# A change to a kernel

A Trainium2 kernel in raw Bass. Each change is traced through the code before it is run; then its result is given, and at the end why.

## The inputs

From the reference program:

~~~python
D_MODEL = 1024
BATCH = 1
SEQ = 256
DEPTH = 2
N_MIXERS = 2
N_CONV_LAYERS = (DEPTH + 1) // 2
N_ATTN_LAYERS = DEPTH // 2
D_FF = 2816
CONV_WIDTH = 3
HEAD_DIM = 64
N_HEADS = D_MODEL // HEAD_DIM
DILATION_GROUPS = ((128, 1), (512, 4), (2048, 16))
N_GROUPS = len(DILATION_GROUPS)
BLOCK = 128
N_BUCKETS = 32
MAX_EXACT = N_BUCKETS // 2
MAX_DISTANCE = 2048
RMS_EPS = 1e-6
NEG_INF = -1e30
DEPTH_2 = 1
RET_HEADS = 4
RET_DK = 128
RET_DV = D_MODEL // RET_HEADS
GDN_HEADS = 4
GDN_DK = 128
GDN_DV = D_MODEL // GDN_HEADS
CHUNK = 64
CONV_K = 4
N_GROUPS_2 = 4
EXPERTS_PER_GROUP = 4
TOP_K = 2
D_FF_EXPERT = 512
ROPE_BASE = 10000.0
NORM_EPS = 1e-6
L2_EPS = 1e-6
N_MOD = 6
RET_QK = RET_HEADS * RET_DK
RET_V = RET_HEADS * RET_DV
GDN_QK = GDN_HEADS * GDN_DK
GDN_V = GDN_HEADS * GDN_DV
IN_WIDTHS = (RET_QK, RET_QK, RET_V, RET_V, GDN_QK, GDN_QK, GDN_V, GDN_V, GDN_HEADS, GDN_HEADS, D_MODEL, D_MODEL)
D_IN = sum(IN_WIDTHS)
F32 = jnp.float32
_drawn_inputs = setup_inputs
def setup_inputs(seed=0):
    out = dict(first_inputs(seed))
    for name, value in second_inputs(seed + 1).items():
        if name != "x":
            out[name + "_2"] = value
    return out
def setup_inputs(seed=0):
    import zlib
    import numpy as np
    out = dict(_drawn_inputs(seed))
    spreads = {}
    factors = {'attn_q_gain': 7.848,
     'attn_k_gain': 7.566,
     'mod_b_2': 4.138,
     'norm_mix_w_2': 8.0,
     'gdn_a_log_2': 4.455,
     'gdn_dt_bias_2': 3.543,
     'gdn_norm_w_2': 8.0,
     'norm_ffn_w_2': 8.0,
     'b_group_2': 8.0,
     'b_router_2': 33.427}
    for name, (base, spread) in spreads.items():
        noise = np.random.default_rng([zlib.crc32(name.encode()), seed]).standard_normal(out[name].shape)
        drawn = base * np.exp(spread * noise) if base else spread * noise
        out[name] = jnp.asarray(drawn.astype(out[name].dtype))
    for name, factor in factors.items():
        out[name] = (out[name] * factor).astype(out[name].dtype)
    return out
~~~

## The kernel

This version passes the check below. Parts that the changes do not touch are left out, as marked.

~~~python
from contextlib import ExitStack
import numpy as np
import concourse.bass as bass
from concourse import mybir
F32 = mybir.dt.float32
F32R = mybir.dt.float32r
ALU = mybir.AluOpType
ACT = mybir.ActivationFunctionType
AX_X = mybir.AxisListType.X
P = 128
T = 256
TT = T // P
D = 1024
KT = D // P
# ... lines 15 to 17 left out
EXPERTS, D_EXP = 16, 512
# ... lines 19 to 31 left out
SPLIT = 3
# ... lines 33 to 36 left out
for _name, _n in (("ffn0", U_FFN), ("conv", U_CONV), ("conv_out", U_OUT), ("ffn1", U_FFN), ("ffn2", U_FFN),
                  ("att", U_ATT), ("att_out", U_OUT), ("ffn3", U_FFN), ("mix", U_MIX), ("mix_out", U_OUT),
                  ("moe", 3 * N_MOE)):
# ... lines 40 to 43 left out
for _name, _n in (("ffn1", 16), ("mix", 16), ("ffn2", 16), ("conv", 24), ("nmix2", 8), ("nffn2", 8), ("c", 8),
                  ("qgain", 3), ("kgain", 3)):
# ... lines 46 to 48 left out
for _name, _n in (("modb", 48), ("taps", 64)):
# ... lines 50 to 62 left out
def build(nc, a, out):
    with ExitStack() as ctx:
# ... lines 65 to 82 left out
        AT, COUNTER = {}, {}
# ... lines 84 to 88 left out
        def S(name):
            name = COUNTER.get(name, name)
            if name not in sems:
                sems[name] = ctx.enter_context(nc.semaphore(name))
            return sems[name]
        def sb(name, shape, dt=F32, scope=ctx):
            return scope.enter_context(nc.sbuf_tensor(name, shape, dt))
# ... lines 96 to 101 left out
        with ExitStack() as sc:
            e_hi = [sb(f"e_hi{i}", [P, 4, P], F32R, sc) for i in range(2)]
            e_lo = [sb(f"e_lo{i}", [P, 4, P], F32R, sc) for i in range(2)]
            hid0_hi, hid0_lo = sb("hid0_hi", [P, 4, T], F32R, sc), sb("hid0_lo", [P, 4, T], F32R, sc)
# ... lines 106 to 108 left out
        ps = ctx.enter_context(nc.psum_tensor("ps", [P, 8, 512], F32))
        GU = [(0, 1), (2, 3)]
        ACC = [4, 5, 6, 7]
        moe_rows = nc.dram_tensor("expert_rows", (2 * T, D), F32, kind="Internal")
# ... lines 113 to 118 left out
            m["prod"] = [sb(f"{tag}_prod{i}", [P, 512], F32, sc) for i in range(2)]
# ... lines 120 to 210 left out
        with ExitStack() as sc:
            xg1_hi, xg1_lo = sb("xg1_hi", [P, KT, T], F32R, sc), sb("xg1_lo", [P, KT, T], F32R, sc)
            with ExitStack() as s2:
                xtok_hi, xtok_lo = sb("xtok_hi", [P, TT, D], F32R, s2), sb("xtok_lo", [P, TT, D], F32R, s2)
# ... lines 215 to 222 stand in the diff
                rw_hi, rw_lo = sb("rw_hi", [P, KT, 20], F32R, s2), sb("rw_lo", [P, KT, 20], F32R, s2)
            ysb_all = sb("ysb", [P, TT, D], F32, sc)
            ysb = [ysb_all[:, i, :] for i in range(2)]
# ... lines 226 to 228 left out
            slot_no = sb("slot_no", [P, T], F32, sc)
            moe_cols = sb("moe_cols", [P, 24], F32, sc)
# ... lines 231 to 235 left out
            key, place = sb("key", [P, 15], F32, sc), sb("place", [P, 15], F32, sc)
            order = sb("order", [P, 15], mybir.dt.int32, sc)
            table, perm = sb("table", [P, 15, 15], F32, sc), sb("perm", [P, 15, 15], F32, sc)
            slot_of, place2, weight2 = (sb(f"by_rank{i}", [P, TT, 15], F32, sc) for i in range(3))
            slot_info = sb("slot_info", [P, TT, 15, 4], F32R, sc)
            winfo, dinfo, weight = (sb(f"by_block{i}", [P, 18], F32, sc) for i in range(3))
            dest = sb("dest", [P, 18], mybir.dt.uint32, sc)
# ... lines 243 to 248 left out
        ident = sb("ident", [P, P])
# ... lines 250 to 281 left out
        def round_ahead(act, first, units=(0, 1)):
# ... lines 283 to 285 left out
        def split_ahead(dve, first, units=(0, 1)):
# ... lines 287 to 289 left out
        def round_unit(act, u, it=None, per=0):
# ... lines 291 to 296 left out
            nc.scalar.activation(hi[u % SPLIT][:, :], raw[raw_slot(u)][:, :], ACT.Copy).then_inc(S("hi_ready"), 1)
        def split_unit(dve, u, it=None, per=0):
# ... lines 299 to 301 left out
            nc.vector.tensor_tensor(lo[u % SPLIT][:, :], raw[raw_slot(u)][:, :], hi[u % SPLIT][:, :].bitcast(F32),
                                    ALU.subtract).then_inc(S("lo_ready"), 1)
# ... lines 304 to 310 left out
        def product(dst, w_hi, w_lo, x_hi, x_lo, start, stop):
            nc.tensor.matmul(dst, w_hi, x_hi, start=start, stop=False, skip_group_check=True)
            nc.tensor.matmul(dst, w_hi, x_lo, start=False, stop=False, skip_group_check=True)
            return nc.tensor.matmul(dst, w_lo, x_hi, start=False, stop=stop, skip_group_check=True)
        def out_unit(pe, u, o_hi, o_lo, k0, first, last, it=None, per=0, between=None):
            pe_wait_unit(pe, u, it, per)
            w_hi = hi[u % SPLIT][:, :].rearrange("p (k n) -> p k n", k=2)
            w_lo = lo[u % SPLIT][:, :].rearrange("p (k n) -> p k n", k=2)
            order = [(k, t) for t in range(TT) for k in range(2)] if last else [(k, t) for k in range(2) for t in range(TT)]
            for step, (k, t) in enumerate(order):
                for n in range(2):
                    if between and (step, n) in between:
                        between[step, n]()
                    ts, ns = slice(t * P, t * P + P), slice(n * 512, n * 512 + 512)
# ... lines 325 to 329 left out
        def tok_unit(pe, u, half, banks, fresh=None, it=None, per=0, between=None):
            pe_wait_unit(pe, u, it, per)
            w_hi = hi[u % SPLIT][:, :].rearrange("p (k n) -> p k n", k=4)
            w_lo = lo[u % SPLIT][:, :].rearrange("p (k n) -> p k n", k=4)
            by_tile = fresh is not None
            for t, k in [(t, k) for t in range(TT) for k in range(4)] if by_tile else [(t, k) for k in range(4) for t in range(TT)]:
                kk, ts = 4 * half + k, slice(t * P, t * P + P)
                if between and (t, k) == (0, 2):
                    between()
                if by_tile and k % 2 == 0:
                    wait_tile_pair(pe, fresh, t, kk // 2)
# ... lines 341 to 350 left out
        def feat_unit(pe, u, bank, turn=None):
            pe_wait_unit(pe, u)
            w_hi = hi[u % SPLIT][:, :].rearrange("p (k n) -> p k n", k=KT)
            w_lo = lo[u % SPLIT][:, :].rearrange("p (k n) -> p k n", k=KT)
# ... lines 355 to 391 left out
        TILE_PARTS = [(half, t) for half in range(2) for t in range(TT)]
# ... lines 393 to 407 left out
        def tiles_act(act, n, gain, next_unit, ahead):
            for i, (half, t) in enumerate(TILE_PARTS):
                ts = slice(t * P, t * P + P)
# ... lines 411 to 421 left out
        def tile_dve(dve, n, half, t, gain):
            i, ts = TILE_PARTS.index((half, t)), slice(t * P, t * P + P)
# ... lines 424 to 449 left out
        def turn_pe(pe, n, src, ready, counts):
            for t in range(TT):
                pe.wait_ge(S(ready), AT.get(ready, 0) + counts[t])
# ... lines 453 to 467 left out
        def turn_dve(dve, n, pairs=range(0, KT, 2)):
            for k in pairs:
# ... lines 470 to 472 left out
                nc.vector.tensor_tensor(xT_lo[:, k:k + 2, :], val[:, k:k + 2, :], xT_hi[:, k:k + 2, :].bitcast(F32),
                                        ALU.subtract).then_inc(S("xT_ready"), 1)
# ... lines 475 to 493 left out
        def ffn_sp(sp, f, w_in, w_out, mod_src=None, mod_ring=None, mod_n=0):
# ... lines 495 to 512 left out
            def step(i, it):
# ... lines 514 to 517 left out
                if f.mod is not None and it is not None:
# ... lines 519 to 522 left out
                    for v in range(2):
                        sp.dma_start(mod_ring[b][:, :, v * 256:v * 256 + 256],
                                     src[:, :, bass.ds(it * 256 + vec[v] * D, 256)]).then_inc(S(f"mod_loaded{b}"), 16)
# ... lines 526 to 555 left out
        def ffn_dve(dve, f, mod_ring=None, mod_part=None, mod_acc=None, mod_n=0, beside_second=None):
            m = f.mem
            def modulation(i, it):
                b = i - f.peel
                dve.wait_ge(S(f"mod_loaded{b}"), it * 32 + (mod_n * 128 + 32))
                for k in range(4):
                    kk = 4 * b + k
# ... lines 563 to 591 left out
                    ins = nc.vector.scalar_tensor_tensor(m["prod"][b][:, c], ps[:, GU[b][t], 256:512], rstd[:, t:t + 1], m["silu"][b][:, c],
                                                         ALU.mult, ALU.mult)
# ... lines 594 to 606 left out
        def ffn_pe(pe, f, then=None, after_first=None):
# ... lines 608 to 623 left out
                        last = nc.tensor.transpose(ps[:, GU[b][0], k * T + t * P:k * T + t * P + P], m["prod"][b][:, c:c + P], ident[:, :])
# ... lines 625 to 1273 left out
        def level_ty_pe(pe, lv):
# ... lines 1275 to 1277 left out
            for t in range(TT):
# ... lines 1279 to 1284 left out
                else:
                    heads(lambda hd, c: nc.tensor.matmul(ps[:, 6 + t, c], ybuf[:, t, hd, :], invT[:, t, hd, :], start=True, stop=True,
                                                         skip_group_check=True)).then_inc(S("gd_ty"), 1)
        INV_DONE = LEVELS - 1
        def gdn_w_pe(pe):
            pe.wait_ge(S("gd_upd1"), INV_DONE)
            pe.wait_ge(S("gd_kg"), 2)
            heads(lambda hd, c: nc.tensor.matmul(ps[:, 4, c], gqk[:, 1, 1, hd, :], invT[:, 1, hd, :], start=True, stop=True,
                                                 skip_group_check=True)).then_inc(S("gd_w"), 1)
        def gdn_u_pe(pe):
# ... lines 1295 to 1297 left out
            for t in range(TT):
                for hd in range(RH):
                    ins = nc.tensor.matmul(wide(4 + 2 * t + hd // 2, hd), invT[:, t, hd, :], gv[:, t, hd, :], start=True, stop=True,
                                           skip_group_check=True)
                ins.then_inc(S("gd_u"), 1)
        def gdn_state_pe(pe):
            pe.wait_ge(S("gd_u_copy0"), AT["gd_u_copy0"] + 2)
            for hd in range(RH):
                ins = nc.tensor.matmul(wide(4 + hd // 2, hd), gqk[:, 0, 1, hd, :], u_sb[0][:, hd, :], start=True, stop=True,
                                       skip_group_check=True)
# ... lines 1308 to 1310 left out
            for hd in range(RH):
                ins = nc.tensor.matmul(wide(6 + hd // 2, hd), dec[:, 0, hd, :], u_sb[0][:, hd, :], start=True, stop=True,
                                       skip_group_check=True)
# ... lines 1314 to 1338 left out
        def ret_scores_pe(pe, hp):
# ... lines 1340 to 1343 left out
            for i in range(2):
                q, k = qrT[:, 0, 2 * hp + i, :], qrT[:, 1, 2 * hp + i, :]
                nc.tensor.matmul(ps[:, 2 + i, 0:T], k[:, 0:P], q, start=True, stop=True, skip_group_check=True)
                nc.tensor.matmul(ps[:, 2 + i, T:T + P], k[:, P:T], q[:, P:T], start=True, stop=True,
                                 skip_group_check=True).then_inc(S(f"ret_score{hp}"), 1)
# ... lines 1349 to 1566 left out
        def merged_hi_act(act, hf):
            if hf:
                wait_used(act, mix_u(N_HALF - 1))
            for b in range(2):
                act.wait_ge(S("mo_turned"), 2 * hf + b + 1)
                nc.scalar.activation(xT_hi[:, 4 * hf + 2 * b:4 * hf + 2 * b + 2, :].rearrange("p k t -> p (k t)"), ps[:, 2 + b, :],
                                     ACT.Copy).then_inc(S("mo_hi"), 1)
        def mix_proj_dve(dve):
# ... lines 1575 to 1591 left out
            for m in range(8):
                split_unit(dve, U0["mix"] + m)
                if m == 3:
                    dve.wait_ge(S("wab_hi"), 1)
                    nc.vector.tensor_tensor(wab_lo[:, :, :], wab[:, :, :], wab_hi[:, :, :].bitcast(F32), ALU.subtract).then_inc(S("wab_lo"), 1)
# ... lines 1597 to 1673 left out
            def then(ins):
                steps[0] += 1
                ins.then_inc(S("gd_small"), 1)
                dve.wait_ge(S("gd_small"), AT["gd_small"] + steps[0])
# ... lines 1678 to 1700 left out
        def gdn_l2_dve(dve):
# ... lines 1702 to 1716 left out
            nc.vector.tensor_tensor(row(GLD, 4), row(GL, 4), row(GC, 4), ALU.subtract).then_inc(S("gd_gld"), 1)
            for t in range(TT):
                dve.wait_ge(S("gd_gb"), AT["gd_gb"] + t + 1)
                for hd in range(RH):
                    i = t * RH + hd
                    nc.vector.tensor_scalar(dec[:, t, hd, :], ps[:, 4 + t, hd * P:hd * P + P], sm[:, GC, i:i + 1], 0.0,
                                            ALU.subtract, ALU.max).then_inc(S("gd_rel"), 1)
# ... lines 1724 to 1782 left out
        def rope_dve(dve, x, c):
# ... lines 1784 to 1795 left out
            nc.vector.tensor_tensor(dst[:, :, :, c, :].rearrange("p t h d -> p (t h) d"),
                                    rtmp[:, 0, :, :, :].rearrange("p t h d -> p (t h) d"),
                                    rtmp[:, 1, :, :, :].rearrange("p t h d -> p (t h) d"),
                                    ALU.add if c else ALU.subtract).then_inc(S("rope_done"), 1)
# ... lines 1800 to 1809 left out
        def gdn_vnew_dve(dve):
            dve.wait_ge(S("gd_u_copy1"), AT["gd_u_copy1"] + 2)
            dve.wait_ge(S("gd_ws"), AT["gd_ws"] + 1)
            for b in range(2):
                nc.vector.tensor_tensor(flat(vnew[:, 2 * b:2 * b + 2, :]), flat(u_sb[1][:, 2 * b:2 * b + 2, :]), ps[:, 4 + b, :],
                                        ALU.subtract).then_inc(S("gd_vnew"), 1)
# ... lines 1816 to 1845 left out
        def merged_lo_dve(dve, hf):
            for b in range(2):
                ks = slice(4 * hf + 2 * b, 4 * hf + 2 * b + 2)
                dve.wait_ge(S("mo_hi"), 2 * hf + b + 1)
                nc.vector.tensor_tensor(xT_lo[:, ks, :].rearrange("p k t -> p (k t)"), ps[:, 2 + b, :],
                                        xT_hi[:, ks, :].rearrange("p k t -> p (k t)").bitcast(F32), ALU.subtract).then_inc(S("mo_lo"), 1)
        DOUBLE = {1: 0, 6: 1, 11: 2}
        N_POS = EXPERTS
        SINGLES = [n for n in range(1, N_POS) if n not in DOUBLE]
        RANK = {n: DOUBLE[n] if n in DOUBLE else len(DOUBLE) + SINGLES.index(n) for n in range(1, N_POS)}
        BLOCKS, GUU, DNU, N_BLOCKS = {}, {}, {}, 0
        for _n in range(N_POS):
            BLOCKS[_n] = (N_BLOCKS, N_BLOCKS + 1) if _n == 0 or _n in DOUBLE else (N_BLOCKS,)
            N_BLOCKS += len(BLOCKS[_n])
        _u = U0["moe"]
        for _n in range(N_POS):
            GUU[_n] = _u
            _u += 4
            if _n >= 2:
                DNU[_n - 1] = (_u, _u + 1)
                _u += 2
# ... lines 1867 to 1886 stand in the diff
            return 2 * (b % 2)
        def y_bank(b):
            return 2 if b in ODD else 4
        Y_ORDER = []
        for _n in range(1, LAST):
            Y_ORDER += sorted(BLOCKS[_n], reverse=True)
        ODD = [BLOCKS[_n][1] for _n in DOUBLE]
        def wait_y_copied(pe, b):
            pe.wait_ge(S("y_copied"), 2 * Y_ORDER.index(b) + 2)
# ... lines 1896 to 1912 left out
        def zero_pool(pool):
# ... lines 1914 to 1916 left out
            for i in range(2 * TT):
                pool.dma_start(moe_rows.ap()[i * P:i * P + P, :], zero[:, :]).then_inc(S("rows_zeroed"), 16)
        def moe_pool(pool):
            pool.wait_ge(S("h_ready"), 28)
            for dst, src in ((strict[:, :], a["strict"]), (slot_no[:, :], a["slot_no"]), (moe_cols[:, :], a["moe_cols"])):
                pool.dma_start(dst, src).then_inc(S("moe_const"), 16)
            pool.dma_start(now[:, :], a["norm_out_w"].rearrange("(o n) -> o n", o=1).to_broadcast([P, D])).then_inc(S("now_loaded"), 16)
# ... lines 1924 to 1941 stand in the diff
            down = a["w_down"].rearrange("o g e (k p) n -> p (o g e) k n", p=P)
            expert = {0: None}
            def pick_expert(src, n, ks):
                if n == 0:
                    return src[:, 0, ks, :]
                return src[:, bass.ds(expert[n], 1), ks, :].rearrange("p e k f -> p (e k) f")
            def load_in(n, i):
                u, ks = GUU[n] + i, slice(2 * i, 2 * i + 2)
# ... lines 1950 to 1971 left out
            for c in range(2):
                for t in range(TT):
                    r = (c * TT + t) * P
                    sp.dma_start(y_back[:, t, c, :], moe_rows.ap()[r:r + P, :]).then_inc(S(f"y_loaded{t}"), 16)
        def router_act(act):
            act.wait_ge(S("router_const"), 80)
            nc.scalar.activation(rw_hi[:, :, :], rw[:, :, :], ACT.Copy).then_inc(S("rw_hi"), 1)
        def moe_act(act):
# ... lines 1980 to 1986 left out
            for t in range(TT):
                act.wait_ge(S("x_turned"), AT["x_turned"] + t + 1)
                for c in range(2):
                    nc.scalar.activation(xtok_hi[:, t, c * 512:c * 512 + 512], ps[:, 4 + 2 * t + c, :], ACT.Copy).then_inc(S("xtok_hi"), 1)
            round_unit(act, GUU[1])
            def gathered(m, f):
                if f % 2 == 0:
                    act.wait_ge(S("fill_hi_mm"), fill_no(m, f))
                    nc.scalar.activation(xg_hi(m)[:, f:f + 2, :].rearrange("p k s -> p (k s)"), ps[:, fill_bank(m, f), :],
                                         ACT.Copy).then_inc(S("fill_hi"), 1)
            def silu(n, *blocks):
                for b in blocks or BLOCKS[n]:
# ... lines 1999 to 2008 stand in the diff
                    act.wait_ge(S("y_odd"), ODD.index(b) + 1)
                else:
                    wait_used(act, DNU[[n for n in BLOCKS if b in BLOCKS[n]][0]][1])
# ... lines 2012 to 2018 stand in the diff
            gathered(0, 6)
            silu(0, 0)
            silu(0, 1)
            round_unit(act, GUU[1] + 1)
            for n in range(1, N_POS):
                for i in range(4):
                    u = GUU[n] + i
                    if n == 1 and i < 2:
                        continue
                    for m, f in FILLED_IN.get(u - 3, ()):
# ... lines 2029 to 2048 left out
                    if n >= 3 and i == 3 and n - 1 in DOUBLE:
                        inner_hi(BLOCKS[n - 1][1])
                if n >= 2:
                    for i in range(2):
                        u = DNU[n - 1][i]
                        for m, f in FILLED_IN.get(u - 3, ()):
                            gathered(m, f)
                        round_unit(act, u)
                        if n == 2 and i == 0:
# ... lines 2058 to 2064 stand in the diff
            inner_hi(BLOCKS[LAST][0])
            round_unit(act, DNU[LAST][1])
            y_copy(BLOCKS[LAST - 1][0])
# ... lines 2068 to 2074 stand in the diff
            nc.vector.tensor_tensor(rw_lo[:, :, :], rw[:, :, :], rw_hi[:, :, :].bitcast(F32), ALU.subtract).then_inc(S("rw_lo"), 1)
        def moe_dve(dve):
            u0 = U0["moe"]
            steps = [0]
            def then(ins):
                steps[0] += 1
                ins.then_inc(S("rt_step"), 1)
                dve.wait_ge(S("rt_step"), steps[0])
# ... lines 2083 to 2092 left out
            nc.vector.tensor_tensor(R2("gx", 4), R2("gl", 4), bc(R("gm", 1), 4), ALU.subtract).then_inc(S("rt_gx"), 1)
# ... lines 2094 to 2103 left out
            nc.vector.tensor_tensor(R2("sx", 4), R2("sm", 4), bc(R("m3", 1), 4), ALU.subtract).then_inc(S("rt_sx"), 1)
# ... lines 2105 to 2126 left out
                then(nc.vector.tensor_scalar(R2("dest", 4)[:, t, :], R2("pr", 4)[:, t, :], moe_cols[:, 16 + t:17 + t], None, ALU.mult))
# ... lines 2128 to 2149 left out
            for t in range(TT):
                permuted(t, 3, slot_of).then_inc(S("slot_ready"), 1)
                dve.wait_ge(S("slot_ready"), AT["slot_ready"] + t + 1)
            split_unit(dve, u0 + 3)
            for t in range(TT):
                for c in range(2):
                    dve.wait_ge(S("xtok_hi"), AT["xtok_hi"] + 2 * t + c + 1)
                    nc.vector.tensor_tensor(xtok_lo[:, t, c * 512:c * 512 + 512], ps[:, 4 + 2 * t + c, :],
                                            xtok_hi[:, t, c * 512:c * 512 + 512].bitcast(F32), ALU.subtract).then_inc(S("xtok_lo"), 1)
# ... lines 2159 to 2162 left out
            def gate_up(n, *blocks):
                for b in blocks or BLOCKS[n]:
                    dve.wait_ge(S("e_silu"), b + 1)
# ... lines 2166 to 2178 stand in the diff
            gathered(0, 3)
            gathered(0, 5)
            gathered(0, 7)
            gate_up(0, 0)
            gate_up(0, 1)
            split_unit(dve, GUU[1] + 1)
            for n in range(1, N_POS):
                for i in range(4):
                    u = GUU[n] + i
                    if n == 1 and i < 2:
                        continue
                    for m, f in FILLED_IN.get(u - 3, ()):
# ... lines 2191 to 2204 stand in the diff
                            gate_up(n - 1)
                        if i == 3 and n - 1 >= 2:
                            inner_lo(BLOCKS[n - 1][0])
                        if i == 3 and n not in DOUBLE:
                            for m, f in FILLED_IN.get(u - 2, ()):
                                gathered(m, f)
                    split_unit(dve, u)
                    if n == 1 and i == 2:
# ... lines 2213 to 2220 left out
                        nc.vector.tensor_tensor(slot_info[:, :, :, 3:4].rearrange("p t n o -> p t (n o)"), weight2[:, :, :],
                                                slot_info[:, :, :, 2:3].bitcast(F32).rearrange("p t n o -> p t (n o)"),
                                                ALU.subtract).then_inc(S("info_vals"), 1)
# ... lines 2224 to 2231 left out
                if n >= 2:
                    for i in range(2):
                        u = DNU[n - 1][i]
                        if i or n < 3 or n in DOUBLE:
                            for m, f in FILLED_IN.get(u - 3, ()):
# ... lines 2237 to 2240 left out
            gate_up(LAST)
            split_unit(dve, DNU[0][0])
            split_unit(dve, DNU[LAST][0])
            inner_lo(BLOCKS[LAST][0])
            split_unit(dve, DNU[LAST][1])
# ... lines 2246 to 2252 stand in the diff
                then(nc.vector.tensor_tensor(y_back[:, t, 0, :], y_back[:, t, 0, :], y_back[:, t, 1, :], ALU.add))
                then(nc.vector.tensor_tensor(y_back[:, t, 0, :], y_back[:, t, 0, :], gate_row[:, 1, :], ALU.mult))
                then(nc.vector.tensor_tensor(h[:, t, :], h[:, t, :], y_back[:, t, 0, :], ALU.add))
        def fill_bank(m, f):
            return (4 + f % 4, 7 if f % 2 == 0 else 4, 7)[min(m, 2)]
        def xg_hi(m):
            return (xT_hi, xg1_hi)[(m + 1) % 2]
# ... lines 2260 to 2266 stand in the diff
                wait_pair(pe, n, k)
                for t in range(TT):
                    ts = slice(t * P, t * P + P)
                    last = product(ps[:, 4, t * 20:t * 20 + 20], xT_hi[:, k, ts], xT_lo[:, k, ts], rw_hi[:, k, :], rw_lo[:, k, :],
                                   k == 0 and t == 0, k == KT - 1)
            last.then_inc(S("rt_mm"), 1)
        def rank_pe(pe):
# ... lines 2274 to 2277 left out
            nc.tensor.matmul(ps[:, 4, 0:E], strict[:, :], chosen[0], start=True, stop=True, skip_group_check=True)
            nc.tensor.matmul(ps[:, 4, E:2 * E], strict[:, :], chosen[1], start=True, stop=False, skip_group_check=True)
            nc.tensor.matmul(ps[:, 4, E:2 * E], ones[:, :], chosen[0], start=False, stop=True, skip_group_check=True)
            nc.tensor.matmul(ps[:, 4, 2 * E:3 * E], ones[:, :], chosen[0], start=True, stop=False, skip_group_check=True)
            nc.tensor.matmul(ps[:, 4, 2 * E:3 * E], ones[:, :], chosen[1], start=False, stop=True, skip_group_check=True).then_inc(S("rank_mm"), 1)
        def moe_pe(pe):
            def back_turn(t):
                for k in range(KT):
                    ins = nc.tensor.transpose(ps[:, 4 + 2 * t + k // 4, (k % 4) * P:(k % 4) * P + P], val[:, k, t * P:t * P + P], ident[:, :])
# ... lines 2287 to 2293 stand in the diff
                    i = 8 * m + f
                    pe.wait_ge(S("fill_hi"), (i + 1) // 2)
                    pe.wait_ge(S("fill_lo"), i // 2)
                elif f >= 4:
                    pe.wait_ge(S("fill_lo" if f % 2 else "fill_hi"), f // 2 - 1)
                k0, src = f - f % 2, xtok_lo if f % 2 else xtok_hi
                for k in range(2):
                    for t in range(TT):
                        last = nc.tensor.matmul(ps[:, fill_bank(m, f), k * T:k * T + T], src[:, t, (k0 + k) * P:(k0 + k) * P + P],
                                                pick[:, t, m * T:m * T + T], start=k == 0 and t == 0, stop=t == TT - 1,
                                                skip_group_check=True)
                last.then_inc(S("fill_lo_mm" if f % 2 else "fill_hi_mm"), 1)
            def gate_up_unit(n, i):
                u = GUU[n] + i
                pe_wait_unit(pe, u)
                w_hi, w_lo = (x[u % SPLIT][:, :].rearrange("p (k g f) -> p k g f", k=2, g=2) for x in (hi, lo))
                if n == 0:
                    x_hi, x_lo = xT_hi, xT_lo
                else:
                    m = BATCH_OF[n]
                    x_hi, x_lo = xg_hi(m), xg_lo(m)
# ... lines 2315 to 2317 left out
                fills = list(FILLED_IN.get(u, ()))
                order = [(b, k) for b in BLOCKS[n] for k in range(2)] if i == 3 else [(b, k) for k in range(2) for b in BLOCKS[n]]
                for j, (b, k) in enumerate(order):
                    if i == k == 0:
                        if b >= 2:
# ... lines 2323 to 2331 stand in the diff
                last.then_inc(S("pair_used"), 1)
            def turn(b):
                pe.wait_ge(S("e_prod"), b + 1)
# ... lines 2335 to 2341 stand in the diff
                pe_wait_unit(pe, u)
                w_hi, w_lo = (x[u % SPLIT][:, :].rearrange("p (k n) -> p k n", k=2) for x in (hi, lo))
                blocks = sorted(BLOCKS[n], reverse=True)
                if i == 0:
                    pe.wait_ge(S("e_lo"), BLOCKS[n][-1] + 1)
                    if n >= 2:
                        wait_y_copied(pe, BLOCKS[n - 1][0])
                for b, k in [(b, k) for b in blocks for k in range(2)] if i else [(b, k) for k in range(2) for b in blocks]:
# ... lines 2350 to 2356 stand in the diff
            def first_down_unit(i):
                u = DNU[0][i]
                pe_wait_unit(pe, u)
                w_hi, w_lo = (x[u % SPLIT][:, :].rearrange("p (k n) -> p k n", k=2) for x in (hi, lo))
                for t in range(TT):
                    ts = slice(t * P, t * P + P)
                    for k in range(2):
                        f = 2 * i + k
                        for c in range(2):
                            cs_ = slice(c * 512, c * 512 + 512)
# ... lines 2367 to 2378 stand in the diff
                last.then_inc(S("pair_used"), 1)
            def info():
                pe.wait_ge(S("info_vals"), AT["info_vals"] + 4)
                pe.wait_ge(S("picked"), 2 * (N_POS - 1))
# ... lines 2383 to 2389 stand in the diff
                pe.wait_ge(S("picked"), 2 * N_POS)
# ... lines 2391 to 2397 stand in the diff
            rank_pe(pe)
            gate_up_unit(0, 2)
# ... lines 2400 to 2426 left out
            pe.wait_ge(S("back_ready"), AT["back_ready"] + 1)
# ... lines 2428 to 2433 left out
        def _(sp):
# ... lines 2435 to 2449 left out
            for t in range(TT):
                sp.wait_ge(S("out_ready"), t + 1)
                sp.dma_start(out.rearrange("o (t p) d -> t p (o d)", p=P)[t], ysb[t]).then_inc(S("stored"), 16)
# ... lines 2453 to 2464 left out
        def _(act):
# ... lines 2466 to 2469 left out
            nc.scalar.activation(cs[:, :], cols[:, COL["c"]:COL["c"] + KT], ACT.Silu).then_inc(S("cs_ready"), 1)
# ... lines 2471 to 2546 left out
        def _(pe):
# ... lines 2548 to 2550 left out
            nc.tensor.transpose(ps[:, 2, 0:ROWS_A], rows_a[0:ROWS_A, :], ident[0:ROWS_A, 0:ROWS_A]).then_inc(S("tables_turned"), 1)
            nc.tensor.transpose(ps[:, 3, 0:ROWS_B], rows_b[0:ROWS_B, :], ident[0:ROWS_B, 0:ROWS_B]).then_inc(S("tables_turned"), 1)
# ... lines 2553 to 2573 left out
def constants():
# ... lines 2575 to 2597 left out
    moe_cols = np.concatenate([np.tile(np.arange(EXPERTS), (P, 1)), token, token + P, token + T, token + T + P, -(token + 2 * T),
# ... lines 2599 to 2632 left out
~~~

## The check

Each version is built for the chip and then run in the instruction-level simulator with its race detector on. The run must end, and the outputs must be finite and agree with the reference within bounds. A version can fail by a data race, a semaphore race, a deadlock, NaN or inf, wrong values, a read of memory that it has not written, or a refusal by the build. The simulator fills memory that was never written with NaN and refuses most reads of bytes that still belong to an earlier tile.

## Change 1, to the kernel above

~~~diff
--- before.py
+++ after.py
@@ -215,8 +215,8 @@
             y_back = sb("y_back", [P, TT, 2, D], F32, sc)
             with ExitStack() as s2:
                 last_hi, last_lo = sb("last_hi", [P, D], F32R, s2), sb("last_lo", [P, D], F32R, s2)
-            pick = sb("pick", [P, TT, 18 * P], F32R, sc)
-            pick_last = sb("pick_last", [P, TT, P], F32, sc)
+            pick = sb("pick", [P, TT, 14 * P], F32R, sc)
+            pick_last = sb("pick_last", [P, TT, P // 2], F32, sc)
             back = sb("back", [P, T], F32R, sc)
             prod = [sb(f"prod{i}", [P, 512], F32, sc) for i in range(2)]
             with ExitStack() as s2:
@@ -1867,20 +1867,25 @@
         LAST = N_POS - 1
         DNU[LAST], DNU[0] = (_u + 1, _u + 2), (_u, _u + 3)
         N_ROUTED = N_BLOCKS - 2
-        N_BATCH = N_ROUTED // 2
-        BATCH_OF = {n: (BLOCKS[n][0] - 2) // 2 for n in range(1, N_POS)}
+        SLOTS = {n: P if 2 * T // (RANK[n] + 1) > P // 2 else P // 2 for n in range(1, N_POS)}
+        FIRST_SLOT, N_SLOTS = {}, 0
+        for _n in range(1, N_POS):
+            for _b in BLOCKS[_n]:
+                FIRST_SLOT[_b] = N_SLOTS
+                N_SLOTS += SLOTS[_n]
+        WIDTH = {b: SLOTS[n] for n in range(1, N_POS) for b in BLOCKS[n]}
+        FULL = sum(WIDTH[b] == P for b in WIDTH)
+        N_BATCH = N_SLOTS // T
+        BATCH_OF = {n: FIRST_SLOT[BLOCKS[n][0]] // T for n in range(1, N_POS)}
+        IN_BATCH = {m: [n for n in BATCH_OF if BATCH_OF[n] == m] for m in range(N_BATCH)}
         FILLED_IN = {}
-        for _n in range(1, N_POS):
-            _m = BATCH_OF[_n] + 1
-            if _m < N_BATCH:
-                for _i in range(4):
-                    _u = GUU[_n] + _i
-                    if _n == 1:
-                        FILLED_IN[_u] = [(_m, _f) for _f in range(3 * _i, min(3 * _i + 3, 8))]
-                    elif len(BLOCKS[_n]) == 2:
-                        FILLED_IN[_u] = [(_m, 2 * _i), (_m, 2 * _i + 1)]
-                    else:
-                        FILLED_IN[_u] = [(_m, 4 * (BLOCKS[_n][0] % 2) + _i)]
+        def rows_of(b):
+            return slice(0, WIDTH.get(b, P))
+        for _m in range(N_BATCH - 1):
+            _units = [GUU[_n] + _i for _n in IN_BATCH[_m] for _i in range(4)]
+            for _f in range(8):
+                _u = _units[_f // 3] if _m == 0 else _units[_f * len(_units) // 8]
+                FILLED_IN.setdefault(_u, []).append((_m + 1, _f))
         def fill_no(m, f):
             return 4 * m + f // 2 + 1
         def gu_bank(b):
@@ -1924,18 +1929,18 @@
             pool.wait_ge(S("moe_const"), 48)
             pool.wait_ge(S("slot_ready"), AT["slot_ready"] + 2)
             for n in range(1, N_POS):
-                b, w = BLOCKS[n][0] - 2, P * len(BLOCKS[n])
+                at, w = FIRST_SLOT[BLOCKS[n][0]], SLOTS[n] * len(BLOCKS[n])
                 for t in range(TT):
                     place = slot_of[:, t, RANK[n]:RANK[n] + 1]
-                    nc.gpsimd.tensor_scalar(pick[:, t, b * P:b * P + w], slot_no[:, 0:w], place, None, ALU.is_equal).then_inc(S("picked"), 1)
-            for t in range(TT):
-                nc.gpsimd.tensor_scalar(pick_last[:, t, :], slot_no[:, 0:P], slot_of[:, t, RANK[LAST]:RANK[LAST] + 1], None,
+                    nc.gpsimd.tensor_scalar(pick[:, t, at:at + w], slot_no[:, 0:w], place, None, ALU.is_equal).then_inc(S("picked"), 1)
+            for t in range(TT):
+                nc.gpsimd.tensor_scalar(pick_last[:, t, :], slot_no[:, 0:SLOTS[LAST]], slot_of[:, t, RANK[LAST]:RANK[LAST] + 1], None,
                                         ALU.is_equal).then_inc(S("picked"), 1)
             pool.wait_ge(S("rows_zeroed"), 64)
-            pool.wait_ge(S("dest_ready"), AT["dest_ready"] + 1)
+            pool.wait_ge(S("dest_ready"), AT["dest_ready"] + 2)
             for i, b in enumerate(Y_ORDER):
                 pool.wait_ge(S("y_copied"), 2 * (i + 1))
-                pool.indirect_dma_start(moe_rows.ap(), bass.IndirectOffsetOnAxis(dest[:, b - 2:b - 1], 0), ysb[i % 2][:, :],
+                pool.indirect_dma_start(moe_rows.ap(), bass.IndirectOffsetOnAxis(dest[rows_of(b), b - 2:b - 1], 0), ysb[i % 2][rows_of(b), :],
                                         None, bounds_check=2 * T - 1, oob_is_err=False).then_inc(S(f"y_stored{i % 2}"), 16)
         def moe_sp(sp):
             gate, up = (a[w].rearrange("o g e (k p) f -> p (o g e) k f", p=P) for w in ("w_gate", "w_up"))
@@ -1999,10 +2004,10 @@
                     wait_used(act, GUU[n] + 3)
                     if b >= 2:
                         act.wait_ge(S("e_turned"), b - 1)
-                    nc.scalar.activation(prod[b % 2][:, :], ps[:, gu_bank(b), :], ACT.Silu).then_inc(S("e_silu"), 1)
+                    nc.scalar.activation(prod[b % 2][rows_of(b), :], ps[rows_of(b), gu_bank(b), :], ACT.Silu).then_inc(S("e_silu"), 1)
             def inner_hi(b):
                 act.wait_ge(S("e_turned"), b + 1)
-                nc.scalar.activation(inner(e_hi, hid0_hi, b), ps[:, 6, :].rearrange("p (k s) -> p k s", k=4), ACT.Copy).then_inc(S("e_hi"), 1)
+                nc.scalar.activation(inner(e_hi, hid0_hi, b), turned_inner(b), ACT.Copy).then_inc(S("e_hi"), 1)
             def y_copy(b):
                 i = Y_ORDER.index(b)
                 if b in ODD:
@@ -2012,7 +2017,7 @@
                 if i >= 2:
                     act.wait_ge(S(f"y_stored{i % 2}"), 16 * (i // 2))
                 for c in range(2):
-                    nc.scalar.activation(ysb[i % 2][:, c * 512:c * 512 + 512], ps[:, y_bank(b) + c, :], ACT.Copy).then_inc(S("y_copied"), 1)
+                    nc.scalar.activation(ysb[i % 2][rows_of(b), c * 512:c * 512 + 512], ps[rows_of(b), y_bank(b) + c, :], ACT.Copy).then_inc(S("y_copied"), 1)
             gathered(0, 0)
             gathered(0, 2)
             gathered(0, 4)
@@ -2058,7 +2063,7 @@
                             inner_hi(3)
                 if n == LAST - 1:
                     act.wait_ge(S("last_turned"), AT["last_turned"] + 1)
-                    nc.scalar.activation(back[:, :], ps[:, 7, 0:T], ACT.Copy).then_inc(S("back_ready"), 1)
+                    nc.scalar.activation(back[rows_of(N_BLOCKS - 1), :], ps[rows_of(N_BLOCKS - 1), 7, 0:T], ACT.Copy).then_inc(S("back_ready"), 1)
             silu(LAST)
             round_unit(act, DNU[0][0])
             round_unit(act, DNU[LAST][0])
@@ -2068,7 +2073,7 @@
             round_unit(act, DNU[0][1])
             wait_used(act, DNU[LAST][1])
             for c in range(2):
-                nc.scalar.activation(last_hi[:, c * 512:c * 512 + 512], ps[:, 4 + c, :], ACT.Copy).then_inc(S("last_hi"), 1)
+                nc.scalar.activation(last_hi[rows_of(N_BLOCKS - 1), c * 512:c * 512 + 512], ps[rows_of(N_BLOCKS - 1), 4 + c, :], ACT.Copy).then_inc(S("last_hi"), 1)
         def router_dve(dve):
             dve.wait_ge(S("router_const"), 80)
             dve.wait_ge(S("rw_hi"), 1)
@@ -2166,13 +2171,14 @@
                     if n == 0:
                         w = by_expert[:, b, 2, 0:1]
                     else:
-                        dve.wait_ge(S("weight_ready"), AT["weight_ready"] + 1)
-                        w = weight[:, b - 2:b - 1]
-                    nc.vector.scalar_tensor_tensor(prod[b % 2][:, :], prod[b % 2][:, :], w, ps[:, gu_bank(b) + 1, :], ALU.mult,
+                        dve.wait_ge(S("weight_ready"), AT["weight_ready"] + 2)
+                        w = weight[rows_of(b), b - 2:b - 1]
+                    inp = prod[b % 2][rows_of(b), :]
+                    nc.vector.scalar_tensor_tensor(inp, inp, w, ps[rows_of(b), gu_bank(b) + 1, :], ALU.mult,
                                                    ALU.mult).then_inc(S("e_prod"), 1)
             def inner_lo(b):
                 dve.wait_ge(S("e_hi"), b + 1)
-                nc.vector.tensor_tensor(inner(e_lo, hid0_lo, b), ps[:, 6, :].rearrange("p (k s) -> p k s", k=4),
+                nc.vector.tensor_tensor(inner(e_lo, hid0_lo, b), turned_inner(b),
                                         inner(e_hi, hid0_hi, b).bitcast(F32), ALU.subtract).then_inc(S("e_lo"), 1)
             split_unit(dve, GUU[1])
             gathered(0, 1)
@@ -2191,14 +2197,15 @@
                         gathered(m, f)
                     if n == 2 and i == 2:
                         dve.wait_ge(S("info_mm"), AT["info_mm"] + 1)
-                        info = ps[:, 5, 0:4 * N_ROUTED].rearrange("p (b q) -> p b q", q=4)
-                        then(nc.vector.tensor_copy(winfo[:, :], info[:, :, 3:4].rearrange("p b q -> p (b q)")))
-                        nc.vector.tensor_tensor(weight[:, :], winfo[:, :], info[:, :, 2:3].rearrange("p b q -> p (b q)"),
-                                                ALU.add).then_inc(S("weight_ready"), 1)
-                        then(nc.vector.tensor_scalar(dinfo[:, :], info[:, :, 1:2].rearrange("p b q -> p (b q)"), 1.0, moe_cols[:, 20:21],
-                                                     ALU.subtract, ALU.mult))
-                        nc.vector.tensor_tensor(dest[:, :], dinfo[:, :], info[:, :, 0:1].rearrange("p b q -> p (b q)"),
-                                                ALU.add).then_inc(S("dest_ready"), 1)
+                        for rs, bs in ((slice(0, P // 2), slice(0, N_ROUTED)), (slice(P // 2, P), slice(0, FULL))):
+                            info = ps[rs, 5, 0:4 * N_ROUTED].rearrange("p (b q) -> p b q", q=4)[:, bs, :]
+                            then(nc.vector.tensor_copy(winfo[rs, bs], info[:, :, 3:4].rearrange("p b q -> p (b q)")))
+                            nc.vector.tensor_tensor(weight[rs, bs], winfo[rs, bs], info[:, :, 2:3].rearrange("p b q -> p (b q)"),
+                                                    ALU.add).then_inc(S("weight_ready"), 1)
+                            then(nc.vector.tensor_scalar(dinfo[rs, bs], info[:, :, 1:2].rearrange("p b q -> p (b q)"), 1.0,
+                                                         moe_cols[rs, 20:21], ALU.subtract, ALU.mult))
+                            nc.vector.tensor_tensor(dest[rs, bs], dinfo[rs, bs], info[:, :, 0:1].rearrange("p b q -> p (b q)"),
+                                                    ALU.add).then_inc(S("dest_ready"), 1)
                         gate_up(1)
                     if n >= 3:
                         if i == 0:
@@ -2246,7 +2253,8 @@
             split_unit(dve, DNU[0][1])
             for c in range(2):
                 dve.wait_ge(S("last_hi"), AT["last_hi"] + c + 1)
-                nc.vector.tensor_tensor(last_lo[:, c * 512:c * 512 + 512], ps[:, 4 + c, :], last_hi[:, c * 512:c * 512 + 512].bitcast(F32),
+                nc.vector.tensor_tensor(last_lo[rows_of(N_BLOCKS - 1), c * 512:c * 512 + 512], ps[rows_of(N_BLOCKS - 1), 4 + c, :],
+                                        last_hi[rows_of(N_BLOCKS - 1), c * 512:c * 512 + 512].bitcast(F32),
                                         ALU.subtract).then_inc(S("last_lo"), 1)
             for t in range(TT):
                 dve.wait_ge(S(f"y_loaded{t}"), 32)
@@ -2260,7 +2268,9 @@
         def xg_lo(m):
             return (xT_lo, xg1_lo)[(m + 1) % 2]
         def inner(ring, first, b):
-            return first[:, :, b * P:b * P + P] if b < 2 else ring[b % 2][:, :, :]
+            return first[:, :, b * P:b * P + P] if b < 2 else ring[b % 2][:, :, rows_of(b)]
+        def turned_inner(b):
+            return ps[:, 6, :].rearrange("p (k s) -> p k s", k=4)[:, :, rows_of(b)]
         def router_pe(pe, n):
             pe.wait_ge(S("rw_lo"), 1)
             for k in range(KT):
@@ -2287,7 +2297,7 @@
                 ins.then_inc(S("x_turned"), 1)
             def fill(m, f):
                 if f == 0:
-                    pe.wait_ge(S("picked"), 2 * max(n for n in BATCH_OF if BATCH_OF[n] == m))
+                    pe.wait_ge(S("picked"), 2 * IN_BATCH[m][-1])
                 if m == 1:
                     pe.wait_ge(S("fill_lo" if f % 2 else "fill_hi"), 4 + f // 2)
                 elif m:
@@ -2323,9 +2333,10 @@
                             pe.wait_ge(S("e_prod"), b - 1)
                         if b - 2 in ODD:
                             wait_y_copied(pe, b - 2)
-                    ss, kk = slice((b % 2) * P, (b % 2) * P + P), 2 * i + k
+                    at, kk = (FIRST_SLOT[b] % T if n else b * P), 2 * i + k
+                    ss = slice(at, at + WIDTH.get(b, P))
                     for g in range(2):
-                        last = product(ps[:, gu_bank(b) + g, :], x_hi[:, kk, ss], x_lo[:, kk, ss], w_hi[:, k, g, :], w_lo[:, k, g, :],
+                        last = product(ps[rows_of(b), gu_bank(b) + g, :], x_hi[:, kk, ss], x_lo[:, kk, ss], w_hi[:, k, g, :], w_lo[:, k, g, :],
                                        kk == 0, kk == KT - 1)
                     if fills and (n == 1 or j in (0, 2)):
                         fill(*fills.pop(0))
@@ -2335,7 +2346,8 @@
                 if b:
                     pe.wait_ge(S("e_lo"), b)
                 for k in range(4):
-                    ins = nc.tensor.transpose(ps[:, 6, k * P:k * P + P], prod[b % 2][:, k * P:k * P + P], ident[:, :])
+                    ins = nc.tensor.transpose(ps[:, 6, k * P:k * P + WIDTH.get(b, P)], prod[b % 2][rows_of(b), k * P:k * P + P],
+                                              ident[rows_of(b), rows_of(b)])
                 ins.then_inc(S("e_turned"), 1)
             def down_unit(n, i):
                 u = DNU[n][i]
@@ -2350,7 +2362,7 @@
                     f, o_hi, o_lo = 2 * i + k, inner(e_hi, hid0_hi, b), inner(e_lo, hid0_lo, b)
                     for c in range(2):
                         cs_ = slice(c * 512, c * 512 + 512)
-                        last = product(ps[:, y_bank(b) + c, :], o_hi[:, f, :], o_lo[:, f, :], w_hi[:, k, cs_], w_lo[:, k, cs_], f == 0, f == 3)
+                        last = product(ps[rows_of(b), y_bank(b) + c, :], o_hi[:, f, :], o_lo[:, f, :], w_hi[:, k, cs_], w_lo[:, k, cs_], f == 0, f == 3)
                     if f == 3 and b in ODD:
                         last.then_inc(S("y_odd"), 1)
                 last.then_inc(S("pair_used"), 1)
@@ -2367,12 +2379,13 @@
                             last = product(ps[:, 2 * t + c, :], hid0_hi[:, f, ts], hid0_lo[:, f, ts], w_hi[:, k, cs_], w_lo[:, k, cs_],
                                            f == 0, False)
                     if i:
+                        rs = rows_of(N_BLOCKS - 1)
                         for c in range(2):
                             cs_ = slice(c * 512, c * 512 + 512)
                             pe.wait_ge(S("last_hi"), AT["last_hi"] + c + 1)
-                            nc.tensor.matmul(ps[:, 2 * t + c, :], back[:, ts], last_hi[:, cs_], start=False, stop=False, skip_group_check=True)
+                            nc.tensor.matmul(ps[:, 2 * t + c, :], back[rs, ts], last_hi[rs, cs_], start=False, stop=False, skip_group_check=True)
                             pe.wait_ge(S("last_lo"), c + 1)
-                            last = nc.tensor.matmul(ps[:, 2 * t + c, :], back[:, ts], last_lo[:, cs_], start=False, stop=True,
+                            last = nc.tensor.matmul(ps[:, 2 * t + c, :], back[rs, ts], last_lo[rs, cs_], start=False, stop=True,
                                                     skip_group_check=True)
                         if t == 0:
                             last.then_inc(S("acc_tile0"), 1)
@@ -2383,7 +2396,8 @@
                 for n in range(1, N_POS):
                     for b in BLOCKS[n]:
                         for t in range(TT):
-                            last = nc.tensor.matmul(ps[:, 5, 4 * (b - 2):4 * (b - 2) + 4], pick[:, t, (b - 2) * P:(b - 1) * P],
+                            last = nc.tensor.matmul(ps[rows_of(b), 5, 4 * (b - 2):4 * (b - 2) + 4],
+                                                    pick[:, t, FIRST_SLOT[b]:FIRST_SLOT[b] + WIDTH[b]],
                                                     slot_info[:, t, RANK[n], :], start=t == 0, stop=t == TT - 1, skip_group_check=True)
                 last.then_inc(S("info_mm"), 1)
             def last_turn():
@@ -2391,7 +2405,7 @@
                 pe.wait_ge(S("fill_hi"), 4 * N_BATCH)
                 pe.wait_ge(S("fill_lo"), 4 * N_BATCH)
                 for t in range(TT):
-                    ins = nc.tensor.transpose(ps[:, 7, t * P:t * P + P], pick_last[:, t, :], ident[:, :])
+                    ins = nc.tensor.transpose(ps[rows_of(N_BLOCKS - 1), 7, t * P:t * P + P], pick_last[:, t, :], ident[:, :])
                 ins.then_inc(S("last_turned"), 1)
             gate_up_unit(0, 0)
             gate_up_unit(0, 1)
~~~

### Trace

1. Hunks in order.
- `pick` goes from 18·P to 14·P columns; `pick_last` goes to 64 columns.
- New tables SLOTS, FIRST_SLOT, WIDTH, FULL, IN_BATCH, `rows_of`; N_BATCH, BATCH_OF and FILLED_IN are recomputed.
- `moe_pool`: pick offsets and widths; `dest_ready` wait +2; scatter on `rows_of(b)`.
- `silu`, `inner_hi`, `y_copy`, `back`, `last_hi` narrowed to `rows_of`.
- `gate_up` waits `weight_ready` +2; `inner_lo` uses `turned_inner`.
- The info block runs twice, once per partition half.
- `last_lo`, `inner`, `turned_inner` narrowed.
- `fill` waits `picked` by IN_BATCH.
- `gate_up_unit` columns, `turn`, `down_unit`, `first_down_unit`, `info`, `last_turn` narrowed.

2. Tables. BLOCKS: 0:(0,1), 1:(2,3), 2:4, 3:5, 4:6, 5:7, 6:(8,9), 7:10, 8:11, 9:12, 10:13, 11:(14,15), 12:16, 13:17, 14:18, 15:19. RANK: 1→0, 6→1, 11→2, 2→3, 3→4, 4→5, 5→6, 7→7, 8→8, up to 15→14. `512 // (RANK+1) > 64` holds for rank 6 (73) and fails for rank 7 (64). Full width: n = 1..6 and 11. Half width: 7, 8, 9, 10, 12, 13, 14, 15. The expert of rank r holds at most 512/(r+1) assignments, so 64 slots are enough from rank 7 if ranks descend by count.
FIRST_SLOT: b2 0, b3 128, b4 256, b5 384, b6 512, b7 640, b8 768, b9 896, b10 1024, b11 1088, b12 1152, b13 1216, b14 1280, b15 1408, b16 1536, b17 1600, b18 1664, b19 1728. N_SLOTS = 1792 = 14·128, which matches `pick`. N_BATCH = 7. IN_BATCH: 0:[1], 1:[2,3], 2:[4,5], 3:[6], 4:[7,8,9,10], 5:[11], 6:[12,13,14,15]. No block straddles a batch.

3. FULL against the block order. FULL counts b2..b9 (8 blocks) plus b14, b15, so it is 10. The second pass of the info block uses `slice(P // 2, P), slice(0, FULL)`, that is columns 0..9, blocks 2..11. Question: are the full blocks the first ten? They are not: columns 8 and 9 are b10 and b11, which are half width, and columns 12 and 13 (b14, b15) are full width. There are two consequences, taken in steps 4 and 5.

4. Upper half, columns 8 and 9. `info()` writes `ps[rows_of(b), 5, 4*(b-2):4*(b-2)+4]`. For b10 and b11 that is partitions 0..63, fp32 columns 32..39. The second pass reads `ps[64:128, 5, 32:40]`, which this matmul group never writes. Question: does anything earlier write it? `fill_bank(0, 1)` = 4 + 1 = 5, and that fill writes `ps[:, 5, 0:512]` on all 128 partitions; `back_turn` also writes bank 5. The Trainium skill, PSUM — Partial Sum Buffer, states that the first matmul of a group clears the bits, not the data, and only in the quadrants it writes. So those bytes hold stale, finite gathered `xtok_lo` values. They land in `weight[64:128, 8:10]` and `dest[64:128, 8:10]`. Neither is read later, since b10 and b11 use `rows_of` = 0..63. The tensor `ps` is a single raw allocation, so no tile changes owner. One side risk remains: arbitrary floats are converted into the uint32 `dest`; the Trainium skill does not say how the simulator treats that.

5. Upper half, columns 12 and 13. `weight[64:128, 12:14]` and `dest[64:128, 12:14]` are outside both passes: the first pass covers partitions 0..63, the second stops at column 9. The old whole-tile writes `weight[:, :]` and `dest[:, :]` are gone, and no other printed line writes these names. The reader: at n = 12, i = 0, `gate_up(n - 1)` runs `gate_up(11)` over b = 14, 15 with `w = weight[rows_of(b), b - 2:b - 1]`. `rows_of(14)` is `slice(0, 128)`, so it reads `weight[0:128, 12:13]`, half of which was never written under this name. The pool later reads `dest[0:128, 12:13]` and `[.., 13:14]` as scatter offsets. This happens on every schedule and for any input. `weight` and `dest` sit in the scope `sc`; scopes such as those at lines 102 to 105 close and reuse SBUF, so the bytes either belonged to an earlier tensor or are fresh and hold NaN. The MoE scope is allocated among several closed scopes for earlier phases, which points to earlier ownership; the allocating lines are partly left out.

6. Fill schedule. m = 0: units of n = 1, f//3 gives 3, 3, 2 fills, as before. Batches 1 and 2 have 8 units, one fill each; as before: `4*(b%2)+i`. Batches 3 and 5 have 4 units with two fills each, as before. Batch 4 has 16 units, f → unit 2f: fills of batch 5 fall on i = 0 and 2 of n = 7..10. Singles have `order` of two entries, and j = 0 pops the one fill. The consumers read `FILLED_IN.get(u - 3)` at gate-up and down units, and `u - 2` at i = 3, which is unit i = 1 and now empty for those n. A fill at GUU[8]+2 is gathered at u = GUU[8]+5, the second down unit, where the DVE condition `i or ...` holds. A fill at GUU[8]+0 is gathered at i = 3. Both even and odd f appear at these places: i = 0 carries f = 0, 2, 4, 6 (ACT), i = 2 carries f = 1, 3, 5, 7 (DVE). All share bank 7, and the wait `fill_hi >= (i+1)//2`, `fill_lo >= i//2` with i = 8m+f holds each fill until the former one is copied. For m = 5, f = 2: `fill_lo >= 21`, the copy of f = 1 at DVE unit GUU[7]+5; PE needs it inside GUU[8], whose split comes after that copy in DVE order. No cycle shows. Buffer reuse: batch 5 writes `xg_hi(5)` = `xT_hi`, read last by batch 3 (n = 6), finished before n = 7 on the PE. Totals `4 * N_BATCH` = 28 agree with 7 batches × 4. In batch 6 no fill occurs, so `last_turn` finds bank 7 free. Lines 2315 to 2317, the batch-ready waits, are left out.

7. Semaphore counts. `weight_ready` and `dest_ready` now get two increments each from the DVE, and both waits ask +2. `then` keeps its own step count. `picked` is still 2 per n plus 2; batch 4 waits 20, batch 6 waits 30. The `picked` counts are consistent.

8. Legality. Matmul outputs of 64 partitions start at partition 0. `turn` for a half block: input [64,128], identity [64,64], output [128,64]. `last_turn`: input [128,64], output [64,128]. `back[rs, ts]` and `last_hi[rs, cs_]` contract over 64 partitions from 0. In the second info pass, `winfo`, `moe_cols` and `ps` all start at partition 64, with one PSUM input each. `turned_inner` reads exactly the columns `turn` writes. SBUF use shrinks. The build should accept it.

9. Weighing. The stale PSUM read of step 4 comes first in time, but it reads written bytes and its results go unused. The certain fault is step 5: `gate_up(11)` reads `weight[64:128, 12]`, which nothing has written, and the scatter then reads unwritten `dest`. The expected first failure is a read of unwritten or earlier-owned memory; NaN on the way is the second candidate.

Verdict before the run: it reads memory that it has not written, or goes out of bounds (chance of passing: 6 in 100).

### Result

The version read memory that it had not written, or went out of bounds.

~~~text
RuntimeError: Attempt to read data for sbuf tensor by_block2 (id: 137) accessed memory that's potentially conflicting with
  - late (line 95, 
~~~

## Trying a fix

Step 5 found it: `by_block2` (id 137) is `weight`, the `i = 2` tensor. The message, cut after "late (line 95,", names conflicting memory. Step 3's `FULL` count sets it off; the upper-half pass must instead end after block 15, column 13, which serves `weight` and `dest` alike.

~~~diff
--- before.py
+++ after.py
@@ -1875,5 +1875,5 @@
                 N_SLOTS += SLOTS[_n]
         WIDTH = {b: SLOTS[n] for n in range(1, N_POS) for b in BLOCKS[n]}
-        FULL = sum(WIDTH[b] == P for b in WIDTH)
+        FULL = max(b for b in WIDTH if WIDTH[b] == P) - 1
         N_BATCH = N_SLOTS // T
         BATCH_OF = {n: FIRST_SLOT[BLOCKS[n][0]] // T for n in range(1, N_POS)}
~~~

`FULL` becomes 15 - 1 = 14, so columns 12 and 13 get all 128 rows in `weight` and `dest`; both still receive two increments. Columns 8 to 11 take stale upper rows of bank 5, which half blocks never use. The failed run's DVE order already passed such reads in columns 8 and 9. Later blocks and the left-out counter offsets remain the risk, smaller than the likelihood of passing. Chance of passing: 77 in 100.

The patched version passed the check.

The pass confirms that `weight` and `dest` now reach column 13 on all 128 partitions. The patched version was not run on a chip. It cures the fault without added order and gives up nothing of the narrowing outside the info block; stale reads grow from columns 8 and 9 to 8 to 11. "must instead end after block 15" is too strong: a separate pass over columns 12 and 13 would serve too.

## Why change 1 failed

The deciding rule comes from the check: for most reads, bytes count as written only for the tensor that last wrote them, partition by partition and column by column, so a write to partitions 0..63 gives a 128-partition reader nothing in the upper half. Before the change, the whole-tile writes `weight[:, :]` and `dest[:, :]` protected these columns.

By the code the failing version would do harm on a chip too (not run): slots 64..127 of blocks 14 and 15 would take leftover bytes as weights and as scatter offsets from `dest`.

The trace in hindsight. Steps 3 and 5 decide the case and hold. Step 5 preferred earlier ownership over NaN from partly left-out allocations; the message settles it by naming `late`. The patched version keeps step 4's stale PSUM read, on four columns instead of two, so the simulator tolerates it and the conversion into uint32 `dest`; the chip was not run. Step 4's account of the stale contents and step 6's ordering rested partly on left-out PE lines; the patched version keeps that schedule.

To carry over. When a whole-tile write is split into partial slices, list the indices each slice covers and compare them with what every reader takes. A count of wide blocks works as a slice bound only if those blocks are contiguous from index 0.
